# A change to a kernel

A Trainium2 kernel in raw Bass. Each change is traced through the code before it is run; then its result is given, and at the end why.

## The inputs

From the reference program:

~~~python
D_MODEL = 1024
BATCH = 1
SEQ = 512
DEPTH = 1
N_META = 16
EPS = 1e-6
ROPE_THETA = 10000.0
GLA_HEADS = 4
GLA_DK = 64
GLA_DV = 128
GLA_LOWRANK = 16
GLA_GATE_NORM = 16.0
GLA_CHUNK = 64
DSA_HEADS = 8
DSA_HD = 64
IDX_HEADS = 8
IDX_HD = 64
TOPK_MAX = 256
Q_BLOCK = 128
D_FF = 2816
GLA_WIDTH = GLA_HEADS * GLA_DV
DSA_WIDTH = DSA_HEADS * DSA_HD
MIX_WIDTH = GLA_WIDTH + DSA_WIDTH
IN_SIZES = (GLA_HEADS * GLA_DK, GLA_HEADS * GLA_DK, GLA_WIDTH, GLA_WIDTH, GLA_LOWRANK,
            DSA_WIDTH, DSA_WIDTH, DSA_WIDTH, IDX_HEADS * IDX_HD, IDX_HD, IDX_HEADS)
IN_COLS = sum(IN_SIZES)
kernel_name = "hymba_gla_dsa_macaron"
_drawn_inputs = setup_inputs
def setup_inputs(seed: int = 0) -> dict:
    key = jax.random.key(seed)
    ks = jax.random.split(key, 20)
    f32 = jnp.float32
    def w(k, shape, fan_in):
        return jax.random.normal(k, shape, f32) * (fan_in ** -0.5)
    def gain(k, shape):
        return 1.0 + 0.02 * jax.random.normal(k, shape, f32)
    return {
        "x": jax.random.normal(ks[0], (BATCH, SEQ, D_MODEL), f32),
        "meta_tokens": jax.random.normal(ks[1], (N_META, D_MODEL), f32),
        "ffn1_norm": gain(ks[2], (DEPTH, D_MODEL)),
        "ffn1_w_gate": w(ks[3], (DEPTH, D_MODEL, D_FF), D_MODEL),
        "ffn1_w_up": w(ks[4], (DEPTH, D_MODEL, D_FF), D_MODEL),
        "ffn1_w_down": w(ks[5], (DEPTH, D_FF, D_MODEL), D_FF),
        "mix_norm": gain(ks[6], (DEPTH, D_MODEL)),
        "w_in": w(ks[7], (DEPTH, D_MODEL, IN_COLS), D_MODEL),
        "gla_w_a2": w(ks[8], (DEPTH, GLA_LOWRANK, GLA_HEADS * GLA_DK), GLA_LOWRANK),
        "gla_b_a": 0.01 * jax.random.normal(ks[9], (DEPTH, GLA_HEADS * GLA_DK), f32),
        "gla_head_norm": gain(ks[10], (DEPTH, GLA_DV)),
        "w_out": w(ks[11], (DEPTH, MIX_WIDTH, D_MODEL), MIX_WIDTH),
        "ffn2_norm": gain(ks[12], (DEPTH, D_MODEL)),
        "ffn2_w_gate": w(ks[13], (DEPTH, D_MODEL, D_FF), D_MODEL),
        "ffn2_w_up": w(ks[14], (DEPTH, D_MODEL, D_FF), D_MODEL),
        "ffn2_w_down": w(ks[15], (DEPTH, D_FF, D_MODEL), D_FF),
        "final_norm": gain(ks[16], (D_MODEL,)),
    }
def setup_inputs(seed=0):
    import zlib
    import numpy as np
    out = dict(_drawn_inputs(seed))
    spreads = {}
    factors = {'ffn1_norm': 4.279,
     'mix_norm': 2.689,
     'gla_b_a': 8.0,
     'gla_head_norm': 6.431,
     'ffn2_norm': 7.825,
     'final_norm': 2.857}
    for name, (base, spread) in spreads.items():
        noise = np.random.default_rng([zlib.crc32(name.encode()), seed]).standard_normal(out[name].shape)
        drawn = base * np.exp(spread * noise) if base else spread * noise
        out[name] = __import__('jax').numpy.asarray(drawn.astype(out[name].dtype))
    for name, factor in factors.items():
        out[name] = (out[name] * factor).astype(out[name].dtype)
    return out
~~~

## The kernel

This version passes the check below. Parts that the changes do not touch are left out, as marked.

~~~python
import math
from contextlib import ExitStack
import concourse.bass as bass
from concourse import mybir
F32 = mybir.dt.float32
F32R = mybir.dt.float32r
U8 = mybir.dt.uint8
ALU = mybir.AluOpType
ACT = mybir.ActivationFunctionType
AX_X = mybir.AxisListType.X
P = 128
D = 1024
KT = D // P
META, SEQ = 16, 512
TOK = META + SEQ
# ... lines 16 to 19 left out
GLA_HEADS, DK, DV = 4, 64, 128
HD = 64
HEADS = 8
# ... lines 23 to 29 left out
GROUPS = [(0, 8), (8, 8), (16, FT - 16)]
# ... lines 31 to 44 left out
NWIN = SEQ // P
# ... lines 46 to 51 left out
OUT_HALVES = [(4, 2), (4, 3), (4, 0), (4, 1), (0, 0), (0, 1), (0, 2), (0, 3)]
# ... lines 53 to 66 left out
def build(nc, x, meta, ffn1, ffn2, mix_norm, w_in, w_a2, b_a, head_norm, w_out, final_norm,
          cos_t, sin_t, out):
    ctx = ExitStack()
    with ctx:
        def sb(name, shape, dt=F32, scope=ctx):
# ... lines 72 to 74 left out
        ps = ctx.enter_context(nc.psum_tensor("ps", [P, 8, 512], F32))
# ... lines 76 to 85 left out
        ident = sb("ident", [P, P])
# ... lines 87 to 101 left out
        pjb = sb("pjb", [P, 8, TOK])
# ... lines 103 to 135 left out
        gr = [cs[:, :, :], pjb[:, 6:8, :]]
        AT = pjb[:, 0:4, :].rearrange("p a n -> p (a n)")
# ... lines 138 to 171 left out
        gqk_scaled, lv_diff, lv_exp, lv_x, lv_mm, at_done = (
            sem("gqk_scaled"), sem("lv_diff"), sem("lv_exp"), sem("lv_x"), sem("lv_mm"), sem("at_done"))
        kd_turned, kd_kept, s_mm, s_new, o_mm = (
            sem("kd_turned"), sem("kd_kept"), sem("s_mm"), sem("s_new"), sem("o_mm"))
        o_sq, o_sum, o_var, o_inv, o_rstd, gr_kept, gr_silu, m_hi, m_lo = (
            sem("o_sq"), sem("o_sum"), sem("o_var"), sem("o_inv"), sem("o_rstd"), sem("gr_kept"),
            sem("gr_silu"), sem("m_hi"), sem("m_lo"))
        gr_turned, gn_kept, o_turned = sem("gr_turned"), sem("gn_kept"), sem("o_turned")
# ... lines 180 to 201 left out
        def keep_x(eng, n):
            c, w = x_cols(n)
            eng.wait_ge(x_turned, n + 1)
            src = ps[:, n % 8, 0:4 * w].rearrange("p (k n) -> p k n", k=4)
            dst = h[:, 4 * (n % 2):4 * (n % 2) + 4, c:c + w]
            if n % 2 == 1:
                eng.activation(dst, src, ACT.Copy).then_inc(x_kept_act, 1)
            else:
                eng.tensor_copy(dst, src).then_inc(x_kept, 1)
        x_kept_act, sq0_done = sem("x_kept_act"), sem("sq0_done")
        def keep_y(eng, half):
            eng.wait_ge(rstd_done, 4)
            for t in range(4):
                eng.wait_ge(y_turned, 4 * half + t + 1)
                src, dst = ps[:, 4 * half + t, :], xin[:, t, 512 * half:512 * half + 512]
                if half:
                    eng.activation(dst, src, ACT.Copy, scale=rout[:, t:t + 1]).then_inc(y_kept_act, 1)
                else:
                    eng.tensor_scalar(dst, src, rout[:, t:t + 1], None, ALU.mult).then_inc(y_kept, 1)
# ... lines 221 to 228 left out
        V_BANKS = {M_GV: [4, 5, 6, 7, 2], M_DV: [0, 1, 2, 3, 4]}
# ... lines 230 to 234 left out
        def lv_ap(ap, g):
            return ap.rearrange("p t (m a b) -> p t m a b", a=2, b=LEVELS[g - 1])
        def lv_x_of(g):
            return (t01 if g == 1 else xb if g % 2 else xa)[:, :, 0:SEQ]
        LV_DVE = 4
        def lv_bank(g):
            return 2 if g % 2 else 0
# ... lines 242 to 245 left out
        S = mask[:, 0:NWIN * 2 * DV].rearrange("p (w t n) -> p w t n", w=NWIN, t=2)
        qe = ikga[:, :, 0:SEQ]
        gq_on, gk_on, gb_on = gq[:, :, META:TOK], gk[:, :, META:TOK], gb[:, :, META:TOK]
# ... lines 249 to 253 left out
        def tokens(w):
            return slice(WIN[w][0], WIN[w][0] + P)
        def pe_mixer(pe, product, product_k, norm_product):
# ... lines 257 to 282 left out
            def out_mm(n, k, dd, c):
                k0, pair = OUT_HALVES[n]
# ... lines 285 to 292 left out
            def out_step(n, k):
                u = H_OUT_U[n]
                if k == 0:
                    pe.wait_ge(w_split, u + RING + 1)
                for dd in range(2):
                    for c in range(3):
                        mm = out_mm(n, k, dd, c)
                    if n >= 4 and k == 3 and dd == 0:
                        mm.then_inc(out_even, 1)
                if k == 3:
                    mm.then_inc(w_used, 1)
# ... lines 304 to 393 left out
            def logits(p):
                for n in (2 * p, 2 * p + 1):
                    b, hd, s, w = att_step(n)
                    pair, e = hd // 2, HD * (hd % 2)
                    pe.matmul(ps[0:w, qk_bank(n), 0:main_keys(b)], pjb[e:e + HD, pair, s:s + w],
                              pjb[e:e + HD, 4 + pair, 0:main_keys(b)], start=True, stop=True).then_inc(qk_done, 1)
            def tails(e):
# ... lines 401 to 405 left out
                for hd in range(e, HEADS, 2):
# ... lines 407 to 410 left out
            def turn_probs(n, t):
# ... lines 412 to 415 left out
                for c in range(b + 1):
                    sc, wc = KEYS[c]
                    mm = pe.transpose(ps[0:wc, 4 + t % 2, c * w:(c + 1) * w], lg[0:w, n % 4, sc:sc + wc],
                                      ident[0:w, 0:w])
                mm.then_inc(p_turned, 1)
            def values(p):
                n = 2 * p
                b, hd, s, w = att_step(n)
                i = n // HEADS
                if n == 0:
                    pe.wait_ge(v_kept, 7)
                if hd == 0 and i == 1:
                    pe.wait_ge(lg_done, HEADS)
                if hd == 0 and i >= 2:
                    pe.wait_ge(o_scaled, i - 1)
                probs_kept(pe, n)
                probs_kept(pe, n + 1)
                o = ps[:, pv_bank(i), (hd // 2) * w:(hd // 2 + 1) * w]
                for c in range(b + 1):
                    wc = KEYS[c][1]
                    for e in range(2):
                        mm = pe.matmul(o[HD * e:HD * (e + 1), :], dv[0:wc, c, (hd + e) * HD:(hd + e + 1) * HD],
                                       pt[0:wc, (n + e) % 3, c * w:(c + 1) * w], start=(c == 0), stop=(c == b))
                        if c == b:
                            mm.then_inc(pv_done, 1)
            def spread_sums(i, t):
                s, w = BLK[ATT_ORDER[i]]
                pe.wait_ge(sum_inv, i + 1)
                turn_free(pe, t - 2)
                for hd in range(HEADS):
                    e, j = HD * (hd % 2), hd // 2
                    mm = pe.matmul(ps[e:e + HD, 4 + t % 2, j * w:(j + 1) * w],
                                   rinv[i % 2][0:w, hd:hd + 1].broadcast_to([w, HD]), ident[0:w, 0:w],
                                   start=True, stop=True)
                mm.then_inc(r_spread, 1)
# ... lines 451 to 461 left out
            for k in range(KT):
                fill_step(k)
                if k in (1, 2):
                    tails(k - 1)
            for p in range(PAIRS):
# ... lines 467 to 480 stand in the diff
            spread_sums(len(BLK) - 1, len(TURNS) - 1)
            gate_steps(2, 2, 4)
            def turn_kd(c):
                if c == 0:
                    pe.wait_ge(kd_ready, 1)
                    pe.wait_ge(r_kept, len(BLK))
                for j in (2 * c, 2 * c + 1):
                    s, n = WIN[FEED[j]]
                    for t in range(2):
                        col = (2 * (j % 2) + t) * P
                        mm = pe.transpose(ps[0:n, 4 + c, col:col + P], kdx[:, t, s:s + n], ident[:, :])
                mm.then_inc(kd_turned, 1)
            def feed_states():
                pe.wait_ge(kd_kept, 3)
                for j, w in enumerate(FEED):
                    n = WIN[w][1]
                    for hd in range(GLA_HEADS):
                        t, e = hd // 2, 64 * (hd % 2)
                        col = (2 * (j % 2) + t) * P
# ... lines 500 to 514 stand in the diff
                    pe.wait_ge(gqk_scaled, 4)
                    pe.wait_ge(gr_kept, 2)
                    pe.wait_ge(o_scaled, len(BLK))
                else:
                    pe.wait_ge(lv_x, 2 * g)
                    if g - 2 <= LV_DVE:
                        pe.wait_ge(at_done, max(g - 1, 1))
                    else:
                        pe.wait_ge(at_act, g - 2 - LV_DVE)
                for w in range(NWIN):
                    for t in range(2):
                        for e in range(2):
                            rows = slice(64 * e, 64 * e + DK)
                            if g == 0:
                                c = (2 * (w % 2) + t) * P
                                mm = pe.matmul(ps[:, 2 * e + w // 2, c:c + P], gk[rows, t, tokens(w)],
                                               gq[rows, t, tokens(w)], start=True, stop=True)
                            else:
                                x = lv_x_of(g)[rows, t, w * P:(w + 1) * P]
                                c = (2 * w + t) * 64
                                mm = pe.matmul(ps[:, lv_bank(g) + e, c:c + 64], x,
                                               x.rearrange("p (m a b) -> p m a b", a=2, b=LEVELS[g - 1])[:, :, 1, :],
                                               start=True, stop=True)
                mm.then_inc(lv_mm, 1)
            level(0)
# ... lines 540 to 542 left out
            level(1)
            gate_steps(3, 0, 4)
            level(2)
            feed_states()
            gate_steps(3, 4, KT)
            level(3)
# ... lines 549 to 569 stand in the diff
                    pe.wait_ge(qe_ready, 1)
                if w >= 2:
                    pe.wait_ge(g_lo, w - 1)
                for t in range(2):
                    for e in range(2):
# ... lines 575 to 582 left out
            def turn_outputs(w):
                pe.wait_ge(o_gated, GLA_HEADS * (w + 1))
                for hd in range(GLA_HEADS):
                    mm = pe.transpose(ps[:, 2 * (w % 2), hd * P:(hd + 1) * P], og[:, w, hd * DV:(hd + 1) * DV],
                                      ident[:, :])
# ... lines 588 to 596 stand in the diff
            out_step(2, 2)
            outputs(3)
            out_step(2, 3)
            turn_outputs(2)
            pe.wait_ge(h_early, 4)
            out_step(3, 0)
            out_step(3, 1)
            turn_outputs(3)
            out_step(3, 2)
            out_step(3, 3)
            for n in range(4, 8):
                if n == 4:
                    pe.wait_ge(g_lo, NWIN)
# ... lines 610 to 619 left out
        N_ATT = HEADS * len(BLK)
        def att_step(n):
            b = ATT_ORDER[n // HEADS]
            return (b, n % HEADS) + BLK[b]
# ... lines 624 to 633 left out
        TURNS = []
        for n_head in range(N_ATT):
            TURNS.append((True, n_head))
            if n_head % HEADS == 3 and n_head > HEADS:
                TURNS.append((False, n_head // HEADS - 1))
        TURNS.append((False, len(BLK) - 1))
        FILL_UNITS = [M_GQK, M_GQK + 1, M_GQK + 2, M_GQK + 3, M_GR, M_GR + 1]
        def fill_kept(eng, m):
            if m < 4:
                eng.wait_ge(gqk_scaled, m + 1)
            else:
                eng.wait_ge(gr_kept, m - 3)
# ... lines 646 to 649 left out
        def turn_free(eng, t):
            is_head, n = TURNS[t]
# ... lines 652 to 655 left out
        def keep_probs(eng, n):
# ... lines 657 to 661 left out
            src, dst = ps[:, 4 + t % 2, 0:(b + 1) * w], pt[:, n % 3, 0:(b + 1) * w]
            if by_dve(n):
                eng.tensor_copy(dst, src).then_inc(pt_dve, 1)
            else:
                eng.activation(dst, src, ACT.Copy).then_inc(pt_act, 1)
        def act_mixer(act, hi, prep_hi, root):
            def keep_part(bank, dst, u, parts):
                ((_, t, n),) = parts
                act.wait_ge(w_used, u + RING + 1)
                act.activation(dst[:, t:t + n], ps[:, bank, 0:n], ACT.Copy).then_inc(pj_kept, 1)
            def keep(bank, dst, rows, u, i=None):
                act.wait_ge(w_used, at(i, 4, u + RING + 1))
                act.activation(halves(dst), ps[0:rows, bank:bank + 2, 0:HALF], ACT.Copy).then_inc(pj_kept, 1)
            def keep_v(dst, m0, blocks, cols, first):
                act.wait_ge(w_used, U_MIX + m0 + 3 + RING + 1)
                act.wait_ge(tok_kept, 4)
                for b, (s, n) in enumerate(blocks[0:first]):
                    src, to = ps[0:n, V_BANKS[m0][b], :], dst[0:n, b]
                    act.activation(to, src, ACT.Copy, scale=rcol[0:n, cols[b]:cols[b] + 1]).then_inc(v_kept, 1)
# ... lines 681 to 688 left out
            for m in range(4):
                act.wait_ge(rope_done, m + 1)
                for e in range(2):
                    rows = slice(HD * e, HD * (e + 1))
                    act.activation(iqs[rows, 2 * m + e, TOPK:TOK], iq[rows, m, TOPK:TOK], ACT.Copy).then_inc(iq_his, 1)
            hi(U_MIX + M_GV + 2)
            act.wait_ge(rope_done, 5)
            act.activation(iks[0:HD, 0, :], ik[0:HD, :], ACT.Copy).then_inc(ik_his, 1)
# ... lines 697 to 735 left out
            def probs(n):
# ... lines 737 to 739 left out
                i = n // HEADS
                if n % HEADS == 0 and i >= 2:
                    act.wait_ge(sum_inv, i - 1)
                act.activation(row, row, ACT.Exp, scale=-1.0, bias=stat[0:w, n % 4:n % 4 + 1],
                               accum_out=psum_of[i % 2][0:w, n % HEADS:n % HEADS + 1]).then_inc(exp_done, 1)
            def keep_spread(i):
                w = BLK[ATT_ORDER[i]][1]
                t = TURNS.index((False, i))
                act.wait_ge(r_spread, i + 1)
                if i:
                    act.wait_ge(m_lo, i)
                act.activation(ospread[:, 0:4 * w], ps[:, 4 + t % 2, 0:4 * w], ACT.Copy).then_inc(r_kept, 1)
            def out_hi(i):
                s, w = BLK[ATT_ORDER[i]]
                act.wait_ge(o_scaled, i + 1)
                act.activation(ah[:, 0:4, s:s + w], ospread[:, 0:4 * w].rearrange("p (j n) -> p j n", j=4),
                               ACT.Copy).then_inc(m_hi, 1)
            def level_exp(g):
                act.wait_ge(lv_diff, 2 * g)
                act.activation(lv_x_of(g), lv_x_of(g), ACT.Exp, scale=-1.0 / GATE_NORM).then_inc(lv_exp, 1)
            probs(0)
            probs(1)
            for p in range(PAIRS):
# ... lines 763 to 785 stand in the diff
            keep_spread(len(BLK) - 1)
            out_hi(len(BLK) - 1)
            level_exp(2)
            def level_take(g):
                b = LEVELS[g - 1]
                act.wait_ge(lv_mm, g + 1)
                for m in range(P // (2 * b)):
                    rows = slice(2 * b * m, 2 * b * m + b)
                    src = ps[rows, lv_bank(g):lv_bank(g) + 2, :].rearrange("p e n -> p (e n)").rearrange(
                        "p (g m b) -> p g m b", g=4 * NWIN, b=b)
                    dst = AT[rows, 0:4 * NWIN * P].rearrange("p (g m a b) -> p g m a b", g=4 * NWIN, a=2, b=b)
                    last = act.activation(dst[:, :, m, 1, :], src[:, :, m, :], ACT.Copy)
                last.then_inc(at_act, 1)
            def kd_keep(c):
                act.wait_ge(kd_turned, c + 1)
                for j in (2 * c, 2 * c + 1):
                    if j % 2 and FEED[j - 1] != NWIN:
                        continue
# ... lines 804 to 828 stand in the diff
                act.activation(part[:, :, META:TOK], part[:, :, META:TOK], ACT.Silu).then_inc(gr_silu, 1)
            level_take(7)
            hi(U_OUT + 4)
            act.activation(scrap[:, :], scrap[:, :], ACT.Sqrt).then_inc(scrap_done, 1)
            def square(w):
                act.wait_ge(o_mm, w + 1)
                if w >= 2:
# ... lines 836 to 841 left out
            def gla_hi(w):
                act.wait_ge(o_turned, w + 1)
                act.activation(ah[:, 4:8, tokens(w)], ps[:, 2 * (w % 2), :].rearrange("p (j n) -> p j n", j=4), ACT.Copy,
# ... lines 845 to 860 left out
            for d in range(KT):
# ... lines 862 to 866 left out
                act.activation(t01[:, d % 2, META:TOK], h[:, d, META:TOK], ACT.Square).then_inc(sq2_done, 1)
        def dve_mixer(dve, prep, prep_lo):
            dve.wait_ge(rstd_done, 2)
            dve.wait_ge(mix_loaded, 48)
            dve.tensor_tensor(cosr, cosr, rstd[:, :], ALU.mult).then_inc(tables_done, 1)
            dve.tensor_tensor(sinr, sinr, rstd[:, :], ALU.mult).then_inc(tables_done, 1)
            dve.wait_ge(tables_done, 2)
            def rope(n, x, s, rows, c):
                dve.wait_ge(swapped[n], 64 if rows == P else 32)
                dve.tensor_tensor(s[0:rows, c:], s[0:rows, c:], sinr[0:rows, c:], ALU.mult).then_inc(rope_sin, 1)
                dve.tensor_tensor(x[0:rows, c:], x[0:rows, c:], cosr[0:rows, c:], ALU.mult).then_inc(rope_cos, 1)
# ... lines 878 to 880 left out
            dve.tensor_scalar(nba, ba, -1.0, None, ALU.mult).then_inc(nba_done, 1)
# ... lines 882 to 884 left out
            dve.scalar_tensor_tensor(out=halves(ga[64:64 + HEADS, :]), in0=ps[64:64 + HEADS, 0:2, 0:HALF],
                                     scalar=HEADS ** -0.5 * HD ** -0.5, in1=halves(rstd[64:64 + HEADS, :]),
                                     op0=ALU.mult, op1=ALU.mult).then_inc(iw_scaled, 1)
            dve.tensor_tensor(halves(ga[0:N_GA, :]), ps[G_COL:G_COL + N_GA, 0:2, 0:HALF],
                              halves(rstd[G_COL:G_COL + N_GA, :]),
                              ALU.mult).then_inc(ga_scaled, 1)
# ... lines 891 to 899 left out
            dve.tensor_tensor(iks[0:HD, 1, :], ik[0:HD, :], iks[0:HD, 0, :].bitcast(F32),
                              ALU.subtract).then_inc(ik_los, 1)
            for hd in range(HEADS):
# ... lines 903 to 905 left out
                dve.tensor_tensor(iq_lo[rows, m, TOPK:TOK], iq[rows, m, TOPK:TOK],
                                  iqs[rows, hd, TOPK:TOK].bitcast(F32), ALU.subtract).then_inc(iq_los, 1)
            dve.wait_ge(w_used, U_MIX + M_GV + 3 + RING + 1)
            for b in range(2, len(WIN)):
                n = WIN[b][1]
                dve.tensor_scalar(gv[0:n, b, :], ps[0:n, V_BANKS[M_GV][b], :], rcol[0:n, RC_WIN[b]:RC_WIN[b] + 1], None,
                                  ALU.mult).then_inc(v_kept_dve, 1)
            for n, (b, hd) in enumerate(INDEX):
# ... lines 914 to 918 left out
                if hd == 0:
                    dve.tensor_scalar(sc, r, weight, None, ALU.mult).then_inc(acc_done, 1)
# ... lines 921 to 925 left out
            for b in range(len(BLK)):
                s, w = BLK[b]
                own = mask[0:w, MASK_AT[b] + s:MASK_AT[b] + s + w]
                if b == 0:
                    dve.memset(mask[0:w, MASK_AT[0]:MASK_AT[0] + META], 0.0).then_inc(tri_done, 1)
# ... lines 931 to 950 left out
            def select_end(pair):
                for c, top, sc in blocks(pair):
                    dve.wait_ge(top_taken, 2 * (pair + 1) * rounds + c + 1)
                    dve.tensor_scalar(sc, sc, TAKEN * 0.5, NEG, ALU.is_gt, ALU.mult).then_inc(mask_done, 1)
            for pair in range(2):
                with dve.Fori(0, rounds // 4) as i:
                    for j in range(4):
                        select(pair, j, i)
                select_end(pair)
# ... lines 960 to 980 left out
            def invert_sums(i):
                w = BLK[ATT_ORDER[i]][1]
                dve.wait_ge(exp_done, HEADS * (i + 1))
# ... lines 984 to 986 left out
            def scale_out(i):
                w = BLK[ATT_ORDER[i]][1]
                dve.wait_ge(pv_done, HEADS * (i + 1))
                dve.wait_ge(r_kept, i + 1)
                dve.tensor_tensor(ospread[:, 0:4 * w], ps[:, pv_bank(i), 0:4 * w], ospread[:, 0:4 * w],
                                  ALU.mult).then_inc(o_scaled, 1)
            def out_lo(i):
                s, w = BLK[ATT_ORDER[i]]
                dve.wait_ge(m_hi, i + 1)
                dve.tensor_tensor(al[:, 0:4, s:s + w], ospread[:, 0:4 * w].rearrange("p (j n) -> p j n", j=4),
                                  ah[:, 0:4, s:s + w].bitcast(F32), ALU.subtract).then_inc(m_lo, 1)
            def keep_fill(m):
                unit = M_GQK + m
                dve.wait_ge(w_used, U_MIX + unit + RING + 1)
                if m in (2, 3):
                    dve.tensor_tensor(halves(pja[:, 4 + m, :]), ps[:, 0:2, 0:HALF], halves(rstd[:, :]),
                                      ALU.mult).then_inc(gqk_scaled, 1)
                else:
                    bank = [0, 1, 0, 0, 0, 1, 6, 7][m]
                    dst = pja[:, 4 + m, :] if m < 4 else gr[(m - 4) // 2][:, m % 2, :]
                    dve.scalar_tensor_tensor(out=dst[:, META:TOK], in0=ps[:, bank, :], scalar=DK ** -0.5 if m < 2 else 1.0,
                                             in1=rstd[:, META:TOK], op0=ALU.mult,
                                             op1=ALU.mult).then_inc(gqk_scaled if m < 4 else gr_kept, 1)
            def gate_work(n):
                if n == 1:
                    dve.wait_ge(gate_ln, 1)
                    dve.wait_ge(gate_neg, 2)
                    dve.tensor_tensor(t01[:, :, :], t01[:, :, :], gb[:, :, :], ALU.add).then_inc(gate_g, 1)
                elif 2 <= n < 2 + 2 * len(WIN):
                    t, (s, w) = (n - 2) // len(WIN), WIN[(n - 2) % len(WIN)]
# ... lines 1017 to 1028 stand in the diff
                                      ALU.subtract).then_inc(kd_diff, 1)
                elif n == 28:
# ... lines 1031 to 1054 stand in the diff
                if p % 4 == 0:
                    keep_fill(p // 4)
                for n in (2 * p, 2 * p + 1):
                    if n + 2 < N_ATT:
                        masked(n + 2)
# ... lines 1060 to 1063 left out
                keep_probs(dve, 2 * p)
                if p > 4 and p % 4 == 2:
                    scale_out(p // 4 - 1)
                if p > 4 and p % 4 == 3:
                    out_lo(p // 4 - 1)
# ... lines 1069 to 1078 stand in the diff
                if g == 0:
                    src = ps[:, 0:4, :].rearrange("p e n -> p (e n)").rearrange("p (g n) -> p g n", n=P)
                    sel = ident[:, :].unsqueeze(1).broadcast_to([P, n16, P])
                    dve.tensor_tensor(AT[:, 0:n16 * P].rearrange("p (g n) -> p g n", n=P), src, sel,
                                      ALU.mult).then_inc(at_done, 1)
# ... lines 1084 to 1094 stand in the diff
                dve.wait_ge(el_exp, 1)
                dve.tensor_copy(S[:, 0, :, :], ps[:, 4, 0:2 * DV].rearrange("p (t n) -> p t n", t=2)).then_inc(s_new, 1)
                for w in range(1, NWIN):
                    dve.wait_ge(s_new, 2 * w - 1)
                    for t in range(2):
                        c = (2 * (w % 2) + t) * P
                        col = t * (NWIN - 1) + w - 1
                        dve.scalar_tensor_tensor(out=S[:, w, t, :], in0=S[:, w - 1, t, :], scalar=elast[:, col:col + 1],
                                                 in1=ps[:, 4 + w // 2, c:c + DV], op0=ALU.mult,
# ... lines 1104 to 1118 stand in the diff
                dve.tensor_tensor(part, ps[:, EARLY_BANK[d], :], part, ALU.add).then_inc(h_early, 1)
            def mean_square(w):
                dve.wait_ge(o_sq, w + 1)
                dve.tensor_reduce(o_ssq[:, w, :], o_square[w % 2].rearrange("p (g n) -> p g n", n=DV), AX_X,
                                  ALU.add).then_inc(o_sum, 1)
                dve.wait_ge(o_sum, w + 1)
                dve.tensor_scalar(o_r[:, w, :], o_ssq[:, w, :], 1.0 / DV, EPS, ALU.mult, ALU.add).then_inc(o_var, 1)
                dve.wait_ge(o_var, w + 1)
                dve.reciprocal(o_r[:, w, :], o_r[:, w, :]).then_inc(o_inv, 1)
            def gate_out(w):
                dve.wait_ge(o_rstd, w + 1)
                for hd in range(GLA_HEADS):
                    t, e = divmod(hd, 2)
                    dve.scalar_tensor_tensor(out=og[:, w, hd * DV:(hd + 1) * DV], in0=o_psum(w)[:, e, t * DV:(t + 1) * DV],
                                             scalar=o_r[:, w, 2 * e + t:2 * e + t + 1], in1=gr[t][:, e, tokens(w)],
                                             op0=ALU.mult, op1=ALU.mult).then_inc(o_gated, 1)
            def gla_lo(w):
                dve.wait_ge(g_hi, w + 1)
                dve.scalar_tensor_tensor(out=al[:, 4:8, tokens(w)], in0=ps[:, 2 * (w % 2), :].rearrange(
                    "p (j n) -> p j n", j=4), scalar=hn, in1=ah[:, 4:8, tokens(w)].bitcast(F32), op0=ALU.mult,
                                         op1=ALU.subtract).then_inc(g_lo, 1)
# ... lines 1140 to 1159 left out
            def add_out(d):
# ... lines 1161 to 1166 left out
                part = h[:, d, META:TOK]
                dve.tensor_tensor(part, ps[:, OUT_BANK[d], :], part, ALU.add).then_inc(h_done, 1)
            def add_square(d):
                dve.wait_ge(sq2_done, d + 1)
                dve.wait_ge(ss_done, 2 * KT + d)
                dve.tensor_tensor(ss[:, META:TOK], ss[:, META:TOK], t01[:, d % 2, META:TOK], ALU.add).then_inc(ss_done, 1)
# ... lines 1173 to 1183 left out
        def _(sp):
            def load(u, src, dst_view, i=None):
                slot = u % RING
                sp.wait_ge(w_split, at(i, RING, u + 1))
                sp.dma_start(dst_view(raw[:, slot, :]), src).then_inc(w_in_slot[slot], 16)
# ... lines 1189 to 1194 left out
            sp.dma_start(xin[0:META, 4, :], meta).then_inc(x_loaded[4], 16)
# ... lines 1196 to 1222 left out
            def load_mix(m):
                u = U_MIX + m
                if m < M_IKW:
                    load(u, win_v[:, :, C_IQ + m * P:C_IQ + (m + 1) * P], cols())
                elif m == M_IKW:
                    slot = u % RING
                    sp.wait_ge(w_split, u + 1)
                    for c, src, n in ((0, C_IK, N_IKW), (G_COL, C_GA, N_GA)):
                        dst = raw[:, slot, :].rearrange("p (k n) -> p k n", k=KT)[:, :, c:c + n]
                        sp.dma_start(dst, win_v[:, :, src:src + n]).then_inc(ikw_loaded if c == 0 else w_in_slot[slot], 16)
                elif M_DQK <= m < M_DV or m >= M_GQK:
                    c = (C_DQK + (m - M_DQK) * P if m < M_DV else C_GQK + (m - M_GQK) * P if m < M_GR
                         else C_GR + (m - M_GR) * P)
                    load(u, win_v[:, :, c:c + P], cols())
                else:
                    c, q = (C_GV, m - M_GV) if m < M_DQK else (C_DV, m - M_DV)
                    load(u, win_v[:, 2 * q:2 * q + 2, c:c + 512], lambda s: s.rearrange("p (k n) -> p k n", k=2))
            def swap(n, tile, dst, rows=P):
# ... lines 1241 to 1253 stand in the diff
                if m < 4:
                    swap(m, iq[:, m, TOPK:TOK], sw[:, m, TOPK:TOK])
                else:
                    sp.wait_ge(rope_done, 1)
                    swap(m, ik[:, :], sw[:, 0, :], HD)
                load_mix(6 + m)
# ... lines 1260 to 1264 left out
            for hd in range(HEADS):
# ... lines 1266 to 1269 left out
            for m in range(11, MIX_UNITS):
                load_mix(m)
# ... lines 1272 to 1274 left out
            for n, (k0, pair) in enumerate(OUT_HALVES):
                load(U_OUT + n, out_v[:, k0:k0 + 4, 2 * P * pair:2 * P * (pair + 1)],
# ... lines 1277 to 1284 left out
        def _(pool):
            pool.sem_inc(w_split, RING)
            pool.memset(ident[:, :], 0.0).then_inc(c_zero, 1)
            pool.memset(ones[:, :], 1.0).then_inc(consts, 1)
            pool.wait_ge(c_zero, 1)
            pool.affine_select(out=ident[:, :], in_=ident[:, :], compare_op=ALU.not_equal, fill=1.0, base=0,
                               pattern=[[-1, P]], channel_multiplier=1).then_inc(consts, 1)
            def lo(u, i=None):
                slot = u % RING
                pool.wait_ge(w_hi, at(i, RING, u + 1))
                pool.tensor_tensor(wl[:, slot, :], raw[:, slot, :], wh[:, slot, :].bitcast(F32),
                                   ALU.subtract).then_inc(w_split, 1)
# ... lines 1297 to 1338 left out
            for n in range(8):
# ... lines 1340 to 1343 left out
                pool.tensor_tensor(s, s, sinr[:, c:], ALU.mult).then_inc(q_sin, 1)
                pool.tensor_tensor(r, r, cosr[:, c:], ALU.mult).then_inc(q_cos, 1)
# ... lines 1346 to 1357 left out
            pool.wait_ge(lv_x, 2 * (NLV - 1))
            run(U_OUT + 2, U_END - U_OUT - 2)
        @block.scalar
        def _(act):
            def hi(u, i=None):
# ... lines 1363 to 1369 left out
                act.activation(wh[:, slot, :], raw[:, slot, :], ACT.Copy).then_inc(w_hi, 1)
            def prep_hi(norm, d, h_count):
                act.wait_ge(h_done, h_count + 1)
                tk = tokens_of(norm)
                act.activation(xh[:, d, tk], h[:, d, tk], ACT.Copy, scale=gains[:, norm, d:d + 1]).then_inc(x_hi, 1)
# ... lines 1375 to 1378 left out
            def ffn(u0, number, norm):
# ... lines 1380 to 1383 left out
                for f0, cnt in GROUPS:
# ... lines 1385 to 1402 left out
                    last = f0 == GROUPS[-1][0]
# ... lines 1404 to 1435 left out
        def _(dve):
# ... lines 1437 to 1441 left out
            def prep(norm, d, h_count):
# ... lines 1443 to 1451 left out
                dve.tensor_tensor(t1[:, tk], h[:, d, tk], h[:, d, tk], ALU.mult).then_inc(sq_done, 1)
# ... lines 1453 to 1455 left out
            def prep_lo(norm, d):
# ... lines 1457 to 1459 left out
                dve.scalar_tensor_tensor(out=xl[:, d, tk], in0=h[:, d, tk], scalar=gains[:, norm, d:d + 1],
                                         in1=xh[:, d, tk].bitcast(F32), op0=ALU.mult,
                                         op1=ALU.subtract).then_inc(x_lo, 1)
# ... lines 1463 to 1469 left out
            def ffn(u0, number, norm):
# ... lines 1471 to 1475 left out
                for f0, cnt in GROUPS:
                    with dve.Fori(0, cnt // 2) as i:
                        for j in range(2):
# ... lines 1479 to 1482 left out
                            dve.tensor_tensor(as_parts(t0[:, tk], norm), psum_parts(bank, norm), as_parts(rstd[:, tk], norm),
                                              ALU.mult).then_inc(gate_scaled, 1)
                            dve.wait_ge(w_used, at(i, 4, u + 2 * j + 1 + RING + 1))
                            dve.wait_ge(a_lo, ONE + at(i, 2, F))
                            dve.tensor_tensor(as_parts(t1[:, tk], norm), psum_parts(bank + 2, norm),
                                              as_parts(rstd[:, tk], norm), ALU.mult).then_inc(up_scaled, 1)
                            dve.wait_ge(silu_done, at(i, 2, F + 1))
                            dve.wait_ge(up_scaled, at(i, 2, F + 3))
                            dve.tensor_tensor(t1[:, tk], t0[:, tk], t1[:, tk], ALU.mult).then_inc(a_prod, 1)
# ... lines 1492 to 1494 left out
                            dve.tensor_tensor(al[:, i * 2 + j, tk], t1[:, tk], ah[:, i * 2 + j, tk].bitcast(F32),
                                              ALU.subtract).then_inc(a_lo, 1)
                    u += 2 * cnt
                    last = f0 == GROUPS[-1][0]
                    for d in range(KT):
# ... lines 1500 to 1502 left out
                        dve.scalar_tensor_tensor(out=as_parts(h[:, d, tk], norm), in0=psum_parts(bank, norm), scalar=0.5,
                                                 in1=as_parts(h[:, d, tk], norm), op0=ALU.mult, op1=ALU.add).then_inc(h_done, 1)
# ... lines 1505 to 1536 left out
            dve.tensor_scalar(rout, ps[:, 7, 0:4], 1.0 / D, EPS, ALU.mult, ALU.add).then_inc(var_done, 1)
# ... lines 1538 to 1541 left out
        def _(pe):
# ... lines 1543 to 1602 left out
            for n in range(10):
                t, half = n // 2, n % 2
                w = x_cols(n)[1]
                if n == 4:
                    pe.wait_ge(const_loaded, 96)
                    pe.transpose(ps[:, 7, 0:4 * KT + 3], vec_rows[:, :],
                                 ident[0:4 * KT + 3, 0:4 * KT + 3]).then_inc(vecs_turned, 1)
# ... lines 1610 to 1623 left out
            for n in range(8):
                half, t = divmod(n, 4)
                tokens = slice(META + t * P, META + (t + 1) * P)
# ... lines 1627 to 1634 left out
                pe.wait_ge(y_done, 4 * (half + 1))
# ... lines 1636 to 1668 left out
~~~

## The check

Each version is built for the chip and then run in the instruction-level simulator with its race detector on. The run must end, and the outputs must be finite and agree with the reference within bounds. A version can fail by a data race, a semaphore race, a deadlock, NaN or inf, wrong values, a read of memory that it has not written, or a refusal by the build. The simulator fills memory that was never written with NaN and refuses most reads of bytes that still belong to an earlier tile.

## Change 1, to the kernel above

~~~diff
--- before.py
+++ after.py
@@ -467,14 +467,16 @@
                 if p + 1 < PAIRS:
                     pe.wait_ge(lg_done, 2 * p + 2)
                     logits(p + 1)
+                if p % 4 == 0 and p:
+                    values(p - 1)
                 fill_step(KT + 2 * p)
-                if p:
+                if p > 4 and p % 4 == 2:
+                    spread_sums(p // 4 - 1, TURNS.index((False, p // 4 - 1)))
+                if p % 4:
                     values(p - 1)
                 fill_step(KT + 2 * p + 1)
                 for n in (2 * p, 2 * p + 1):
                     turn_probs(n, TURNS.index((True, n)))
-                if p % 4 == 1 and p > 4:
-                    spread_sums(p // 4 - 1, TURNS.index((False, p // 4 - 1)))
             pe.wait_ge(lg_done, N_ATT)
             gate_steps(2, 0, 2)
             values(PAIRS - 1)
@@ -500,15 +502,15 @@
                         mm = pe.matmul(ps[e:e + DK, 4 + j // 2, col:col + DV], kdt[0:n, j, t, e:e + DK],
                                        gv[0:n, w, hd * DV:(hd + 1) * DV], start=True, stop=True)
                 mm.then_inc(s_mm, 1)
-            def turn_gates(w):
-                if w == 0:
+            def turn_gates(pair):
+                if pair == 0:
                     pe.wait_ge(s_new, 1 + 2 * (NWIN - 1))
-                    pe.wait_ge(gr_kept, 4)
-                elif w >= 2:
-                    pe.wait_ge(gn_kept, 2 * (w - 1))
-                for hd in range(GLA_HEADS):
-                    mm = pe.transpose(ps[:, 4 + w % 2, hd * P:(hd + 1) * P], gr[hd // 2][:, hd % 2, tokens(w)],
-                                      ident[:, :])
+                else:
+                    pe.wait_ge(gn_kept, 2)
+                for w in range(NWIN):
+                    for t in range(2):
+                        c = (2 * (w % 2) + t) * P
+                        mm = pe.transpose(ps[:, 4 + w // 2, c:c + P], gr[pair][:, t, tokens(w)], ident[:, :])
                 mm.then_inc(gr_turned, 1)
             def level(g):
                 if g == 0:
@@ -549,21 +551,17 @@
             pe.wait_ge(gr_kept, 4)
             out_step(0, 0)
             out_step(0, 1)
-            turn_gates(0)
-            turn_gates(1)
             level(4)
             out_step(0, 2)
+            turn_gates(0)
+            level(5)
             out_step(0, 3)
-            turn_gates(2)
-            turn_gates(3)
-            level(5)
-            pe.wait_ge(gn_kept, 2 * NWIN)
+            turn_gates(1)
+            level(6)
+            pe.wait_ge(gn_kept, 4)
             out_step(1, 0)
+            level(7)
             out_step(1, 1)
-            level(6)
-            out_step(1, 2)
-            out_step(1, 3)
-            level(7)
             def outputs(w):
                 if w == 0:
                     pe.wait_ge(at_act, NLV - 1 - LV_DVE)
@@ -588,9 +586,11 @@
                 mm.then_inc(o_turned, 1)
             outputs(0)
             outputs(1)
+            out_step(1, 2)
+            out_step(1, 3)
+            turn_outputs(0)
             pe.wait_ge(h_early, 2)
             out_step(2, 0)
-            turn_outputs(0)
             out_step(2, 1)
             outputs(2)
             turn_outputs(1)
@@ -763,23 +763,23 @@
                 for n in (2 * p, 2 * p + 1):
                     if n + 2 < N_ATT:
                         probs(n + 2)
+                    if p > 4 and n % HEADS == 4:
+                        keep_spread(p // 4 - 1)
                     if n == 20:
                         level_exp(1)
                     if n == 22:
                         act.wait_ge(gate_cum, 2 * len(WIN))
                         act.activation(qe, gb_on, ACT.Exp, scale=-1.0 / GATE_NORM).then_inc(qe_exp, 1)
-                    if n == 24:
+                    if n == 26:
                         act.wait_ge(kd_diff, 2)
                         act.activation(kdx, kdx, ACT.Exp, scale=-1.0 / GATE_NORM).then_inc(kd_exp, 1)
-                    if n == 26:
+                    if n == 27:
                         act.activation(elast[:, 0:2 * (NWIN - 1)].rearrange("p (t w) -> p t w", t=2),
                                        gb[:, :, META + P - 1:META + (NWIN - 1) * P:P], ACT.Exp,
                                        scale=-1.0 / GATE_NORM).then_inc(el_exp, 1)
+                if p > 4 and p % 4 == 3:
+                    out_hi(p // 4 - 1)
                 keep_probs(act, 2 * p + 1)
-                if p > 4 and p % 4 == 2:
-                    out_hi(p // 4 - 1)
-                if p > 4 and p % 4 == 1:
-                    keep_spread(p // 4 - 1)
                 if p % 4 == 0:
                     hi(U_MIX + M_GR + p // 4)
             hi(U_OUT + 1)
@@ -804,25 +804,25 @@
                     n, cnt = WIN[FEED[j]][1], 1 if c == 0 else 2
                     act.activation(kdt[0:n, j:j + cnt, :, :].rearrange("p j t n -> p (j t n)"),
                                    ps[0:n, 4 + c, 2 * P * (j % 2):2 * P * (j % 2 + cnt)], ACT.Copy).then_inc(kd_kept, 1)
-            def keep_gates(w):
-                act.wait_ge(gr_turned, w + 1)
-                for pair in range(2):
-                    act.activation(gr[pair][:, :, tokens(w)], ps[:, 4 + w % 2, 2 * P * pair:2 * P * (pair + 1)].rearrange(
-                        "p (t n) -> p t n", t=2), ACT.Copy).then_inc(gn_kept, 1)
+            def keep_gates(pair):
+                act.wait_ge(gr_turned, pair + 1)
+                for half in range(2):
+                    dst = gr[pair][:, :, META + 2 * P * half:META + 2 * P * (half + 1)].rearrange(
+                        "p t (w n) -> p w t n", w=2)
+                    act.activation(dst, ps[:, 4 + half, :].rearrange("p (w t n) -> p w t n", w=2, t=2),
+                                   ACT.Copy).then_inc(gn_kept, 1)
             kd_keep(0)
             kd_keep(1)
             level_exp(3)
             hi(U_OUT + 2)
             level_exp(4)
+            level_exp(5)
             keep_gates(0)
-            keep_gates(1)
-            level_exp(5)
             hi(U_OUT + 3)
-            keep_gates(2)
-            keep_gates(3)
             level_exp(6)
             act.wait_ge(at_done, LV_DVE + 1)
             level_take(5)
+            keep_gates(1)
             level_exp(7)
             level_take(6)
             for part in gr:
@@ -1017,12 +1017,13 @@
                     dve.wait_ge(gate_g, 1)
                     dve.tensor_tensor_scan(gb[:, t, s:s + w], ones[:, 0:w], t01[:, t, s:s + w], 0.0, ALU.mult,
                                            ALU.add).then_inc(gate_cum, 1)
-                elif n == 14:
+                elif n in (12, 14):
                     dve.wait_ge(gate_cum, 2 * len(WIN))
-                    level_diff(1)
+                    level_diff(1, n // 14)
                 elif n == 18:
                     dve.tensor_tensor(kdx[:, :, 0:META], gb[:, :, META - 1:META].broadcast_to([P, 2, META]), gb[:, :, 0:META],
                                       ALU.subtract).then_inc(kd_diff, 1)
+                elif n == 20:
                     b4 = gb[:, :, META:N_KD].rearrange("p t (w n) -> p t w n", n=P)
                     x4 = kdx[:, :, META:N_KD].rearrange("p t (w n) -> p t w n", n=P)
                     dve.tensor_tensor(x4, b4[:, :, :, P - 1:P].broadcast_to([P, 2, NWIN - 1, P]), b4,
@@ -1031,24 +1032,26 @@
                     dve.wait_ge(kd_exp, 1)
                     dve.wait_ge(gqk_scaled, 4)
                     dve.tensor_tensor(kdx, kdx, gk[:, :, 0:N_KD], ALU.mult).then_inc(kd_ready, 1)
-                elif n == 30:
-                    level_x(1)
-                elif n == 34:
+                elif n in (30, 34):
+                    level_x(1, n // 34)
+                elif n == 36:
                     dve.wait_ge(qe_exp, 1)
                     dve.tensor_tensor(qe, qe, gq_on, ALU.mult).then_inc(qe_ready, 1)
-            def level_diff(g):
+            def level_diff(g, a):
                 if g >= 4:
                     dve.wait_ge(lv_mm, g - 1)
                 b5, x5 = lv_ap(gb_on, g), lv_ap(lv_x_of(g), g)
                 s = LEVELS[g - 1]
                 ref = b5[:, :, :, 0, s - 1:s].broadcast_to([P, 2, b5.shape[2], s])
-                dve.tensor_tensor(x5[:, :, :, 0, :], ref, b5[:, :, :, 0, :], ALU.subtract).then_inc(lv_diff, 1)
-                dve.tensor_tensor(x5[:, :, :, 1, :], b5[:, :, :, 1, :], ref, ALU.subtract).then_inc(lv_diff, 1)
-            def level_x(g):
+                if a == 0:
+                    dve.tensor_tensor(x5[:, :, :, 0, :], ref, b5[:, :, :, 0, :], ALU.subtract).then_inc(lv_diff, 1)
+                else:
+                    dve.tensor_tensor(x5[:, :, :, 1, :], b5[:, :, :, 1, :], ref, ALU.subtract).then_inc(lv_diff, 1)
+            def level_x(g, a):
                 dve.wait_ge(lv_exp, g)
-                x5, k5, q5 = lv_ap(lv_x_of(g), g), lv_ap(gk_on, g), lv_ap(gq_on, g)
-                dve.tensor_tensor(x5[:, :, :, 1, :], x5[:, :, :, 1, :], q5[:, :, :, 1, :], ALU.mult).then_inc(lv_x, 1)
-                dve.tensor_tensor(x5[:, :, :, 0, :], x5[:, :, :, 0, :], k5[:, :, :, 0, :], ALU.mult).then_inc(lv_x, 1)
+                x5 = lv_ap(lv_x_of(g), g)[:, :, :, a, :]
+                other = lv_ap(gq_on if a else gk_on, g)[:, :, :, a, :]
+                dve.tensor_tensor(x5, x5, other, ALU.mult).then_inc(lv_x, 1)
             masked(0)
             masked(1)
             for p in range(PAIRS):
@@ -1069,10 +1072,10 @@
             last = len(BLK) - 1
             invert_sums(last)
             keep_fill(5)
+            scale_out(last)
             dve.wait_ge(p_turned, N_ATT)
-            level_diff(2)
-            scale_out(last)
-            out_lo(last)
+            level_diff(2, 0)
+            level_diff(2, 1)
             def level_take(g):
                 dve.wait_ge(lv_mm, g + 1)
                 n16 = 4 * NWIN
@@ -1084,11 +1087,16 @@
                 else:
                     b = LEVELS[g - 1]
                     dve.wait_ge(at_done, g)
-                    src = ps[:, lv_bank(g):lv_bank(g) + 2, :].rearrange("p e n -> p (e n)").rearrange(
-                        "p (g m b) -> p g m b", g=n16, b=b)
+                    m = P // (2 * b)
+                    src = ps[:, lv_bank(g):lv_bank(g) + 2, :].rearrange("p e n -> p (e n)")
                     sel = lvm[:, g - 1, :].rearrange("p (m a b) -> p m a b", a=2, b=b)[:, :, 1, :]
-                    sel = sel.unsqueeze(1).broadcast_to([P, n16, P // (2 * b), b])
                     dst = AT[:, 0:n16 * P].rearrange("p (g m a b) -> p g m a b", g=n16, a=2, b=b)[:, :, :, 1, :]
+                    if m > b:
+                        src = src.rearrange("p (g m b) -> p g b m", g=n16, b=b)
+                        sel, dst = sel.rearrange("p m b -> p b m"), dst.rearrange("p g m b -> p g b m")
+                    else:
+                        src = src.rearrange("p (g m b) -> p g m b", g=n16, b=b)
+                    sel = sel.unsqueeze(1).broadcast_to([P, n16] + list(sel.shape[1:]))
                     dve.copy_predicated(dst, sel, src).then_inc(at_done, 1)
             def states():
                 dve.wait_ge(s_mm, 1)
@@ -1104,15 +1112,19 @@
                                                  op1=ALU.add).then_inc(s_new, 1)
             level_take(0)
             for g in range(2, NLV):
-                level_x(g)
+                level_x(g, 0)
+                level_x(g, 1)
                 if g + 1 < NLV:
-                    level_diff(g + 1)
+                    level_diff(g + 1, 0)
+                    level_diff(g + 1, 1)
                 if g - 1 <= LV_DVE:
                     level_take(g - 1)
-                if g in (2, 3):
-                    keep_fill(4 + g)
-                if g == 4:
+                if g == 2:
+                    out_lo(last)
+                    keep_fill(6)
+                if g == 3:
                     states()
+                    keep_fill(7)
             def add_early(d):
                 dve.wait_ge(w_used, U_OUT + (d - 4) // 2 + RING + 1)
                 part = h[:, d, META:TOK]
@@ -1241,13 +1253,12 @@
                 for a in range(0, rows, 32):
                     b = a ^ 32
                     sp.dma_start(dst[a:a + 32, :], tile[b:b + 32, :]).then_inc(swapped[n], 16)
-            for m in range(4):
+            for m in range(5):
                 load_mix(m)
             sp.wait_ge(h_done, H_OUT)
             for dst, src in ((cosr, cos_t), (sinr, sin_t)):
                 sp.dma_start(dst[:, :], src).then_inc(mix_loaded, 16)
             sp.dma_start(wa2[:, :, :], w_a2.rearrange("k (t n) -> k t n", n=P)).then_inc(mix_loaded, 16)
-            load_mix(4)
             load_mix(5)
             for m in range(5):
                 sp.wait_ge(pj_kept, m + 1)
~~~

### Trace

1. Hunks in order.
   - PE loop: `values(p - 1)` moves ahead of `fill_step` when p % 4 == 0. `spread_sums` moves from p % 4 == 1 to p % 4 == 2 (banks 4/5, `r_spread`).
   - `turn_gates` now goes by pair (banks 4 and 5, `gr_turned` 2, `gn_kept` 4).
   - PE tail: `level(5..7)`, the gate turns, `out_step(1, *)` and `turn_outputs(0)` are reordered.
   - ACT loop: `keep_spread`, `out_hi`, the `kdx` exp and the `elast` exp move.
   - `keep_gates` goes by pair, and `keep_gates(1)` now follows `level_take(5)`.
   - DVE `gate_work`: `level_diff(1)`, `level_x(1)` and the `kd_diff` work are split; `qe_ready` moves to n = 36.
   - DVE tail: `scale_out(last)` moves earlier and `out_lo(last)` later; `level_take` permutes m and b for small b; `states` moves to g = 3 and `keep_fill(7)` follows it.
   - SP: `load_mix(4)` goes ahead of the `h_done` wait.

2. Attention turns. N_ATT is 40 and PAIRS is 20. `TURNS` places (False, 0) after head 11, at t = 12. PE now issues it at p = 6, after heads 10 and 11 and before head 12, so the order of turns is kept. The other trips are p = 10, 14, 18. Turn 14 (head 13) needs turn 12 freed, which means `r_kept` 1. ACT reaches `keep_spread(0)` at n = 12, after `probs(14)`. That needs `masked(14)`, which DVE issues before its `keep_probs(12)`. No cycle.

3. Output scaling. DVE `scale_out(0)` at p = 6 waits `r_kept` 1, given in step 2, and `pv_done` 8, from `values(3)`. ACT `out_hi(0)` at p = 7 waits `o_scaled` 1. DVE `out_lo(0)` at p = 7 comes after `masked(17)`, so `probs(17)` is not held. `keep_spread(1)` at p = 10 waits `m_lo` 1. At p = 8 `values(7)` needs heads 14 and 15 kept, and both are kept in trip 7.

4. `gate_work`. The scans take n = 2..11. At n = 12, `gate_cum` 10 is awaited, then `level_diff(1, 0)`; 14 // 14 = 1 gives the other half. ACT waits `lv_diff` 2 at n = 20. `kd_diff` rises at n = 18 and 20, before the ACT wait for 2 at n = 26. `kd_exp` is then met by DVE at n = 28, and `el_exp` at n = 27 precedes `states`. 30 // 34 = 0 and 34 // 34 = 1, so `lv_x` reaches 2. `b4` and `x4` are defined inside the n = 20 branch that uses them. The call of `gate_work` is left out.

5. `level_take` views. `act.activation` takes row slices for levels 5 to 7, which fits b = 16, 32, 64, so DVE has b = 1, 2, 4, 8. For b = 1, m = 64: `src` is [P,16,1,64], `dst` [P,16,1,64], `sel` [P,1,64] broadcast to the same. For b = 8, m = 8 is not greater, so the old order stays. All three operands are permuted alike, so the values are unchanged.

6. DVE tail against PE. `level(3)` needs `lv_x` 6 and `at_done` 2; both precede `states`. `feed_states` follows `level(2)`, so `s_mm` arrives while DVE is at g = 3. `keep_fill(7)` waits for the second part of `gate_steps(3, ...)`, which needs nothing later from DVE. `level(4)` needs `at_done` 3, incremented before `states`. `out_lo(last)` still precedes `keep_fill(7)`, whose `gr_kept` 4 PE awaits before `out_step(0, 0)`. Whether `ospread` shares bytes with `xb` is left out.

7. Gate turn layout. For pair 0, w = 3, t = 1: bank 5, column (2·1+1)·128 = 384. `keep_gates` half 1 reads (w t n) from bank 5 and stores [w = 1, t = 1] at META + 384, which is `tokens(3)`. The layout matches. The dropped `gr_kept` 4 wait still stands ahead of `out_step(0, 0)`. Banks 4 and 5 are free after `s_new` 1 + 2·3 = 7.

8. Could the tail deadlock? ACT runs `level_exp(5)` (`lv_diff` 10, behind `lv_mm` 4), then `keep_gates(0)`. PE reaches `turn_gates(0)` after `level(4)`. `turn_gates(1)` waits `gn_kept` 2. `level_take(5)` waits `lv_mm` 6, given by `level(5)`, which PE issues earlier. `keep_gates(1)` waits `gr_turned` 2, also earlier than `level(6)`. `level(7)` waits `at_act` 1 and `lv_x` 14. `out_step(1, 3)` comes before the first `o_gated` wait. Nothing closes a cycle.

9. Who orders the SiLU's read of `gr[1]` after `keep_gates(1)` wrote it? After `for part in gr:` the next line is directly `act.activation(part[...], part[...], ACT.Silu)`, with no wait on `gn_kept`. In the old version the order came through PE: `pe.wait_ge(gn_kept, 2 * NWIN)` (8) stood before `level(6)`, and ACT's `level_take(6)` waited `lv_mm` 7, incremented by `level(6)`. All gate writes therefore had completed before the SiLU.

10. The same path in the new version. PE order is `turn_gates(1)`, `level(6)`, then `pe.wait_ge(gn_kept, 4)`. `lv_mm` 7 now implies only `gn_kept` 2, through the wait in `turn_gates(1)`. That covers `gr[0]` but not `gr[1]`. ACT after `keep_gates(1)` has `level_exp(7)` waiting `lv_diff` 14, which DVE raises after `lv_mm` 6. Then comes `level_take(6)` waiting `lv_mm` 7, then the two SiLUs. Neither wait descends from `gn_kept` 3 or 4. `level_take(7)`, whose `lv_mm` 8 would cover it, comes after the SiLUs.

11. Does ACT's own queue close it? The Trainium skill's VectorE page (DRAIN section) says the flush does not make a same-engine read-after-write safe, reports a stale ScalarE accumulator operand as well, and notes that AWS's compiler treats such a pair as needing a semaphore. It also says one intervening DVE op removed the measured effect, so real staleness here is doubtful. The code guards such pairs itself: `dve.wait_ge(s_new, 2 * w - 1)`, `dve.wait_ge(o_sum, w + 1)`, `dve.wait_ge(tables_done, 2)`. A detector that orders by semaphores sees the write and the read of `pjb[:, 6:8, META:TOK]` as unordered.

12. Remaining places. `turn_outputs(0)` ahead of `h_early` 2 waits `o_gated` 4, with `out_step(1, 3)` already issued. SP's `load_mix(4)` is paced by `w_split`; its earlier place needs only units already converted, though `RING` and the aliases are left out.

13. Weighing. Turn order, counts, layouts and deadlock paths close. The one open place is the second SiLU on `gr[1]`, whose ordering edge was lost when `level(6)` moved ahead of the `gn_kept` wait. It is missing on every schedule. The forecast is a data race reported there, unless the detector accepts ScalarE queue order over that distance.

Verdict before the run: it fails with a data race (chance of passing: 24 in 100).

### Result

The version failed with a data race.

~~~text
RaceCondition: Single-core race (core 0)
READ(pjb) without proper synchronization with prior op WRITE(pjb) which is Activation instruction #313, but this READ is only synchronized with Activation instructions through #308.
Prior Instruction I-1795 : ACT Activation wait:S[gr_turned]>=2 out=[dt.float32@pjb_set+3184:[[4224, 128], [128, 2], [528, 2], [1, 128]]] in=[dt.float32@ps_set+2048:[[4096, 128], [1, 512]], 0, 1, 0] func=ActivationFunctionType.Copy  update:S[gn_kept]++1
Current Instruction I-1803 : ACT Activation out=[dt.float32@pjb_set+3184:[[4224, 128], [528, 2], [1, 512]]] in=[dt.float32@pjb_set+3184:[[4224, 128], [528, 2], [1, 512]], 0, 1, 0] func=ActivationFunctionType.Silu  update:S[gr_silu]++1
~~~

## Trying a fix

Steps 9 and 10 found it: the `gr_turned` >= 2 write at `pjb` offset 3184 (6·528 + 16) is `keep_gates(1)`, half 0; the reader is the second SiLU, on `gr[1]`. ACT must wait for `gn_kept` 4 before the loop.

~~~diff
--- before.py
+++ after.py
@@ -826,4 +826,5 @@
             level_exp(7)
             level_take(6)
+            act.wait_ge(gn_kept, 4)
             for part in gr:
                 act.activation(part[:, :, META:TOK], part[:, :, META:TOK], ACT.Silu).then_inc(gr_silu, 1)
~~~

The wait counts both halves of both pairs, so every gate write completes before either SiLU reads. All four increments come from earlier ACT instructions whose `gr_turned` PE reaches without the SiLU, so no cycle arises, and PE keeps its order. What remains is a second fault hidden behind this one, in `turn_outputs(0)`, the output banks or left-out lines; the printed orders there look closed. Chance of passing: 85 in 100.

The patched version passed the check.

The run confirms that the wait closes the reported pair and that no further fault showed in the simulator; the patched version was not run on a chip. It cures the fault, since the wait asks for all four copies. It asks for a little more than the first SiLU needs: the one on `gr[0]` needs only `gn_kept` 2, yet it now waits for 4 as well. The reordered hunks all stay.

## Why change 1 failed

The rule comes from the message: in the check, ScalarE queue order alone does not order a read after an earlier write. Such a read needs a wait that descends from the completion of the write, or an explicit drain between the two.

In the first kernel that cover was indirect. PE waited for all eight gate copies before `level(6)`, and ACT's `level_take(6)` waited for that level. Now that chain reaches back only to `gn_kept` 2.

Chip harm is unclear. The Trainium skill's TensorE page calls ScalarE strict FIFO, but its VectorE page reports same-engine read-after-write as unsafe. That page measured that one intervening DVE op removes the staleness. At least four ACT instructions intervene here; that case was not run.

The trace in hindsight. The forecast was right. Steps 9 and 10 decided it, and both hold. Step 11 rightly said that a detector that orders by semaphores sees the pair as unordered. Step 13 still left open that ScalarE queue order might be accepted, and the message shows that it is not.

Step 5 rested on `LEVELS`, which is left out. Step 6 left the bytes of `ospread` and `xb` open and assumed the unseen body of `gate_steps`. Step 12 left `RING` and the aliases of the earlier `load_mix(4)` open. The patched version keeps all those lines and adds only the wait, so in the simulator these doubts close.

To carry over. When a wait on one engine is moved past an instruction whose semaphore another engine waits on, check each buffer that was ordered only through that chain, including a write and a later read on the same ScalarE queue.
